# A change to a kernel

A Trainium2 kernel in raw Bass. Each change is traced through the code before it is run; then its result is given, and at the end why.

## The inputs

From the reference program:

~~~python
D_MODEL = 2048
BATCH = 1
SEQ = 256
DEPTH = 2
N_A_LAYERS = DEPTH // 2
N_B_LAYERS = DEPTH - N_A_LAYERS
RWKV_HEAD = 64
RWKV_HEADS = D_MODEL // RWKV_HEAD
D_DECAY_LORA = max(32, int(round(1.8 * D_MODEL ** 0.5 / 32)) * 32)
D_AAA_LORA = max(32, int(round(1.8 * D_MODEL ** 0.5 / 32)) * 32)
D_GATE_LORA = max(32, int(round(0.6 * D_MODEL ** 0.8 / 32)) * 32)
GN_EPS = 64e-5
MOBA_HEAD_DIM = 128
MOBA_HEADS = D_MODEL // MOBA_HEAD_DIM
MOBA_BLOCK = 256
MOBA_TOPK = 3
MOBA_Q_CHUNK = 32
NEG = -1e30
D_FF = ((8 * D_MODEL // 3 + 255) // 256) * 256
ALPHA = (2 * DEPTH) ** 0.25
BETA = (8 * DEPTH) ** -0.25
LN_EPS = 1e-5
kernel_name = "yoco_rwkv7_moba_deepnorm"
_drawn_inputs = setup_inputs
def setup_inputs(seed: int = 0) -> dict:
    key = jax.random.key(seed)
    ks = iter(jax.random.split(key, 40))
    f32 = jnp.float32
    D, F, H, N = D_MODEL, D_FF, RWKV_HEADS, RWKV_HEAD
    A, Bn = N_A_LAYERS, N_B_LAYERS
    HD = MOBA_HEADS * MOBA_HEAD_DIM
    def dense(shape, fan_in, scale=1.0):
        return jax.random.normal(next(ks), shape, f32) * (scale * fan_in ** -0.5)
    def noise(shape, s):
        return jax.random.normal(next(ks), shape, f32) * s
    ratio = jnp.arange(D, dtype=f32) / (D - 1)
    w0_base = -6.0 + 5.0 * ratio ** 0.85 + 0.5
    return {
        "x": jax.random.normal(next(ks), (BATCH, SEQ, D), f32),
        "a_mix": jax.random.uniform(next(ks), (A, 6, D), f32, 0.1, 0.9),
        "a_w_r": dense((A, D, D), D),
        "a_w_k": dense((A, D, D), D),
        "a_w_v": dense((A, D, D), D),
        "a_w_o": dense((A, D, D), D, BETA),
        "a_w0": w0_base[None, :] + noise((A, D), 0.1),
        "a_w1": dense((A, D, D_DECAY_LORA), D, 0.1),
        "a_w2": dense((A, D_DECAY_LORA, D), D_DECAY_LORA, 0.1),
        "a_a0": noise((A, D), 0.1),
        "a_a1": dense((A, D, D_AAA_LORA), D, 0.1),
        "a_a2": dense((A, D_AAA_LORA, D), D_AAA_LORA, 0.1),
        "a_g1": dense((A, D, D_GATE_LORA), D),
        "a_g2": dense((A, D_GATE_LORA, D), D_GATE_LORA),
        "a_k_k": 0.85 + noise((A, D), 0.02),
        "a_k_a": 1.0 + noise((A, D), 0.02),
        "a_r_k": -0.04 + noise((A, H, N), 0.02),
        "a_lnx_w": 1.0 + noise((A, D), 0.02),
        "a_lnx_b": noise((A, D), 0.02),
        "kv_w_k": dense((D, HD), D),
        "kv_w_v": dense((D, HD), D),
        "b_w_q": dense((Bn, D, HD), D),
        "b_w_o": dense((Bn, HD, D), HD, BETA),
        "ffn_w_gate": dense((DEPTH, D, F), D),
        "ffn_w_up": dense((DEPTH, D, F), D),
        "ffn_w_down": dense((DEPTH, F, D), F, BETA),
        "ln1_w": 1.0 + noise((DEPTH, D), 0.02),
        "ln1_b": noise((DEPTH, D), 0.02),
        "ln2_w": 1.0 + noise((DEPTH, D), 0.02),
        "ln2_b": noise((DEPTH, D), 0.02),
    }
def setup_inputs(seed=0):
    import zlib
    import numpy as np
    out = dict(_drawn_inputs(seed))
    spreads = {}
    factors = {'a_w1': 8.0,
     'a_w2': 8.0,
     'a_a0': 5.771,
     'a_a1': 8.0,
     'a_a2': 8.0,
     'a_k_k': 8.0,
     'a_k_a': 8.0,
     'a_r_k': 7.811,
     'a_lnx_w': 8.0,
     'a_lnx_b': 8.0}
    for name, (base, spread) in spreads.items():
        noise = np.random.default_rng([zlib.crc32(name.encode()), seed]).standard_normal(out[name].shape)
        drawn = base * np.exp(spread * noise) if base else spread * noise
        out[name] = __import__('jax').numpy.asarray(drawn.astype(out[name].dtype))
    for name, factor in factors.items():
        out[name] = (out[name] * factor).astype(out[name].dtype)
    return out
~~~

## The kernel

This version passes the check below. Parts that the changes do not touch are left out, as marked.

~~~python
from contextlib import ExitStack
import numpy as np
import concourse.bass as bass
from concourse import mybir
F32 = mybir.dt.float32
F32R = mybir.dt.float32r
ALU = mybir.AluOpType
ACT = mybir.ActivationFunctionType
AX = mybir.AxisListType
P = 128
D = 2048
T = 256
TT = T // P
KT = D // P
NB = 512
NJ = D // NB
FF = 5632
FT = FF // P
FB = FF // NB
# ... lines 20 to 25 stand in the diff
CJ = KT // KC
CF = FT // KC
LR = 96
LG = 256
HD = 64
CHUNK = 64
PAIRS = D // P
GROUPS = PAIRS // 2
# ... lines 34 to 94 left out
PH = {}
_c = _j = 0
for _name, _jobs, _per in (("proj", 10, CJ), ("wo", NJ, CJ), ("up0", 2 * FB, CJ), ("down0", NJ, CF), ("kvq", 12, CJ),
                           ("ao", NJ, CJ), ("up1", 2 * FB, CJ), ("down1", NJ, CF)):
    assert _c % RING == 0 and _j % 2 == 0
    PH[_name] = (_c, _j)
# ... lines 101 to 104 left out
class Count:
    def __init__(self, sem):
        self.sem, self.base, self.n = sem, 0, 0
    def up(self, ins):
        ins.then_inc(self.sem, 1)
# ... lines 110 to 112 left out
    def enter(self, i, per):
        self.start, self.per = self.n, per
        self.base = i * per + self.start
        self.n = 0
    def leave(self, trips):
        assert self.n == self.per, (self.n, self.per)
        self.base, self.n = 0, self.start + trips * self.per
def trunk(nc, x, rows, rwkv_rows, lora, w, consts, ln_rows, y):
    with ExitStack() as ctx:
        def sem(name):
            return ctx.enter_context(nc.semaphore(name))
# ... lines 124 to 136 left out
        raw = sb("raw", [P, RING, KC, NB])
# ... lines 138 to 145 left out
        ident = sb("ident", [P, P])
# ... lines 147 to 153 left out
        common = sb("common", [P, 36 * 256])
        hThi = sb("hThi", [P, FT, T], F32R)
        hTlo = sb("hTlo", [P, FT, T], F32R)
        ps = ctx.enter_context(nc.psum_tensor("ps", [P, 8, NB], F32))
        def carve(base, at, *shape):
            n = int(np.prod(shape))
            v = base[:, at:at + n]
            if len(shape) == 1:
                return v
            names = "abcd"[:len(shape)]
            return v.rearrange(f"p ({' '.join(names)}) -> p {' '.join(names)}", **{q: n for q, n in zip(names[:-1], shape[:-1])})
        KB = 256
# ... lines 166 to 197 left out
        def mask(at, *shape):
            return carve(masks, at - C_TI, *shape)
# ... lines 200 to 212 left out
        g2p = [tmp("rec2", 2, 2 * P) for _ in range(3)]
        E = carve(big, 36 * KB, 2, TT, 2 * P)
        BH = (A_, K_)
        rk = carve(big, 32 * KB, NB)
        ntmp = carve(big, 36 * KB, TT, NB)
        zf = carve(big, 104 * KB + KB // 2, WHOLE * KC, T)
        rawf = raw[:].rearrange("p s k n -> p s (k n)").rearrange("p s (k n) -> p s k n", k=FK)
        H = carve(common, 0, TT, D)
# ... lines 221 to 226 stand in the diff
        spare = alo.rearrange("p (s k m) t -> p s k (m t)", s=RING, k=KC)
        done = carve(held, 0, TT, D)
        done_k = [done[:, t, 0:KC * NB].rearrange("p (k n) -> p k n", k=KC) for t in range(TT)]
        held_hi = [spare[:, 0], spare[:, 2], done_k[0], carve(held, 32 * KB, KC, NB)]
        held_lo = [spare[:, 1], spare[:, 3], done_k[1], done[:, :, KC * NB:KC * NB + NB]]
        Kn = carve(big, 40 * KB, TT, D)
        Vn = carve(big, 56 * KB, TT, D)
        Qn = carve(big, 72 * KB, TT, D)
# ... lines 235 to 239 left out
        raw_landed = [sem(f"raw_landed{s}") for s in range(RING)]
        hi_done, split_done, chunk_used = sem("hi_done"), sem("split_done"), sem("chunk_used")
        bank_free = [sem("bank_free0"), sem("bank_free1")]
        x_in = [sem(f"x_in{b}") for b in range(NX)]
        warm_set = sem("warm_set")
        rows_in, lnrows_in, wa2_in, id_in = (sem(n) for n in ("rows_in", "lnrows_in", "wa2_in", "id_in"))
        lora1_in = [sem(f"lora1_in{q}") for q in range(NP)]
        lora1_step = sem("lora1_step")
        xt_made, xt_copied, xx_done, rows_made = (
            sem(n) for n in ("xt_made", "xt_copied", "xx_done", "rows_made"))
        lmix_done, lora1_made, lora1_copied, ones_set, lora2_made, lora2_copied = (
            sem(n) for n in ("lmix_done", "lora1_made", "lora1_copied", "ones_set", "lora2_made", "lora2_copied"))
        mix_done, mixhi_done, act_ready = sem("mix_done"), sem("mixhi_done"), sem("act_ready")
        dve_step = sem("dve_step")
        masks_in, h0_in, wb_in, cap_in = (sem(n) for n in ("masks_in", "h0_in", "wb_in", "cap_in"))
        cum_made, cum_read, decay_done, nat_done = (sem(n) for n in ("cum_made", "cum_read", "decay_done", "nat_done"))
        pc_made, pc_set = sem("pc_made"), sem("pc_set")
        ix_set, iz_made, iz_set, ixt_made, ixt_set, first_set, moved = (
            sem(n) for n in ("ix_set", "iz_made", "iz_set", "ixt_made", "ixt_set", "first_set", "moved"))
        y_centred, y_squared = sem("y_centred"), sem("y_squared")
        names = ("tr_made arT_set bkT_set g_made g_set av_made av_set uhw_made uhw_set "
                 "post_made s_made s_set y_made y_set")
        lq = [{n: sem(f"lane{s}_{n}") for n in names.split()} for s in range(2)]
        zz_done, idle_set, y_normed, pool_step = (sem(n) for n in ("zz_done", "idle_set", "y_normed", "pool_step"))
        parb_in, parw_in = ([sem(f"{n}{s}") for s in range(2)] for n in ("parb_in", "parw_in"))
        g2_in = [sem(f"g2_in{s}") for s in range(3)]
        bonus_set, last_z = sem("bonus_set"), sem("last_z")
        npar_in, rk_in, sq_asked, sq_done = (sem(n) for n in ("npar_in", "rk_in", "sq_asked", "sq_done"))
        fill_landed = [sem(f"fill_landed{s}") for s in range(RING)]
        fill_used, fill_copied = sem("fill_used"), sem("fill_copied")
        ix_turned, xt_kept = sem("ix_turned"), sem("xt_kept")
        nk_done = sem("nk_done")
        gate_made, gate_kept = sem("gate_made"), sem("gate_kept")
        z_tr, z_tr_done = sem("z_tr"), sem("z_tr_done")
        zt_kept, zhi_done, w_used = sem("zt_kept"), sem("zhi_done"), sem("w_used")
# ... lines 275 to 281 stand in the diff
        block = ctx.enter_context(nc.Block())
        @block.sync
        def _(sp):
            def chunk(c, s, src):
                if not isinstance(c, int) or c >= RING:
                    sp.wait_ge(split_done, c - (RING - 1))
                sp.dma_start(raw[:, s], src.rearrange("(k p) n -> p k n", p=P)).then_inc(raw_landed[s], 16)
            def stream(c0, mats, kt, col):
                for n, m in enumerate(mats):
                    for j in range(kt // KC):
                        c = n * (kt // KC) + j
                        chunk(c0 + c, c % RING, m[j * KC * P:(j + 1) * KC * P, col])
            def stream_first(c0, m, done):
                for ch in range(CJ):
                    rows = m[ch * KC * P:(ch + 1) * KC * P, 0:NB]
                    if c0 + ch in LANDED:
                        s = ch % RING
                        sp.wait_ge(raw_landed[s], (c0 // RING + 1) * 16)
                        sp.wait_ge(chunk_used, done)
                        sp.dma_start(land[:, ch - RING], rows.rearrange("(k p) n -> p k n", p=P)).then_inc(raw_landed[s], 16)
                    else:
                        chunk(c0 + ch, ch % RING, rows)
            def stream_next(c0, m, cs):
                for ch in range(CJ):
                    rows = m[ch * KC * P:(ch + 1) * KC * P, cs]
                    if ch < PLAIN:
                        sp.wait_ge(chunk_used, c0 - CJ + ch + 1)
                        sp.wait_ge(raw_landed[ch], ((c0 + ch) // RING) * 16)
                        sp.dma_start(raw[:, ch], rows.rearrange("(k p) n -> p k n", p=P)).then_inc(raw_landed[ch], 16)
                    else:
                        chunk(c0 + ch, ch % RING, rows)
            def blocks(c0, mats, kt, n, n0=0):
                per = len(mats) * kt // KC
                if per % RING:
                    with sp.Fori(0, n // 2) as i:
# ... lines 317 to 324 stand in the diff
            xv = x[0].rearrange("(t p) d -> p t d", p=P)
            for b in range(NX):
                cs = slice(XPIECES[b] * P, XPIECES[b + 1] * P)
                if b > 1:
                    sp.wait_ge(x_in[b - 2], 16)
                sp.dma_start(xn[:, :, cs], xv[:, :, cs]).then_inc(x_in[b], 16)
            sp.wait_ge(lora1_in[NP - 1], 48)
            stream(0, [w["k"]], KT, slice(0, NB))
# ... lines 333 to 336 left out
            def load_g2(g):
                if g >= 3:
                    sp.wait_ge(gate_made, g - 2)
                sp.dma_start(g2p[g % 3], lora["g2"][:, g * 2 * P:(g + 1) * 2 * P].rearrange("(k p) n -> p k n", p=P)).then_inc(g2_in[g % 3], 16)
            for n in range(LATE * KT // FK):
                if n == RING:
                    sp.wait_ge(chunk_used, PH["wo"][0])
# ... lines 344 to 347 left out
                if n < RING:
                    sp.wait_ge(split_done, PH["wo"][0] - RING + n + 1)
                else:
                    sp.wait_ge(fill_used, n - RING + 1)
                sp.dma_start(rawf[:, s], w["v"][ch * FK * P:(ch + 1) * FK * P, cs].rearrange("(k p) n -> p k n", p=P)).then_inc(fill_landed[s], 16)
            for g in range(3, GROUPS):
                load_g2(g)
            for g in range(WHOLE):
                sp.wait_ge(fill_used, LATE * KT // FK - RING + g + 1)
                sp.dma_start(raw[:, g], w["o"][g * KC * P:(g + 1) * KC * P, 0:NB].rearrange("(k p) n -> p k n", p=P)).then_inc(fill_landed[g], 16)
            for e, (b, ch) in enumerate(ZOUT):
                if e < RING:
                    sp.wait_ge(w_used, e + 1)
                chunk(PH["wo"][0] + e, e % RING, w["o"][ch * KC * P:(ch + 1) * KC * P, b * NB:(b + 1) * NB])
# ... lines 362 to 364 left out
            blocks(PH["up0"][0] + 2 * CJ, [w["gate"][0], w["up"][0]], KT, FB - 1, 1)
            blocks(PH["down0"][0], [w["down"][0]], FT, NJ)
# ... lines 367 to 371 left out
            for e, (b, ch) in enumerate(OUT):
                chunk(PH["ao"][0] + e, e % RING, w["ao"][ch * KC * P:(ch + 1) * KC * P, b * NB:(b + 1) * NB])
# ... lines 374 to 376 left out
            blocks(PH["up1"][0] + 2 * CJ, [w["gate"][1], w["up"][1]], KT, FB - 1, 1)
            blocks(PH["down1"][0], [w["down"][1]], FT, NJ)
            yv = y[0].rearrange("(t p) d -> p t d", p=P)
            for t in range(TT):
                for b in range(NJ):
                    cs = slice(b * NB, (b + 1) * NB)
                    sp.wait_ge(h_done, 3 * TT + t * NJ + b + 1)
                    sp.dma_start(yv[:, t, cs], Zn[:, t, cs]).then_inc(y_out, 16)
            sp.wait_ge(y_out, 16 * TT * NJ)
        @block.gpsimd
        def _(pool):
# ... lines 388 to 482 left out
            lnw = lambda n: ln_rows[n // 2, n % 2].partition_broadcast(P)
            def load_wb(n, ready, value):
                pool.wait_ge(ready, value)
                nc.gpsimd.dma_start(wb, lnw(n)).then_inc(wb_in, 16)
            def root(n, t):
                pool.wait_ge(var_set, n * TT + t + 1)
                nc.gpsimd.tensor_tensor(rstd[:, t:t + 1], var[:, t:t + 1], small[:, 0:1], ALU.pow).then_inc(root_set, 1)
# ... lines 490 to 497 stand in the diff
            nc.gpsimd.dma_start(cap, consts[:, C_CAP:C_END]).then_inc(cap_in, 16)
# ... lines 499 to 504 stand in the diff
                root(3, t)
        def half(n):
            return slice(n * CHUNK, (n + 1) * CHUNK)
        @block.tensor
        def _(pe):
            mm, tr = nc.tensor.matmul, nc.tensor.transpose
            def chunk(c, ch, parity, kt, hi, lo):
                s = (ch + (CF * parity if kt == FT else 0)) % RING
                pe.wait_ge(split_done, c + (ch + 1))
                for k2 in range(KC):
                    k = ch * KC + k2
                    for t in range(TT):
                        o, tok = ps[:, 2 * parity + t, :], slice(t * P, (t + 1) * P)
                        mm(o, hi[:, k, tok], whi[:, s, k2, :], start=(k == 0), stop=False)
                        mm(o, hi[:, k, tok], wlo[:, s, k2, :], start=False, stop=False)
                        last = mm(o, lo[:, k, tok], whi[:, s, k2, :], start=False, stop=(k == kt - 1))
                last.then_inc(chunk_used, 1)
            def job(c, u, parity, kt, hi, lo):
                pe.wait_ge(bank_free[parity], u + 1)
                for ch in range(kt // KC):
                    chunk(c, ch, parity, kt, hi, lo)
            def last_job(c, u, kt, hi, lo):
                per = kt // KC
                kept = 2 * RING if c + per == CHUNKS else RING
                pe.wait_ge(bank_free[1], u + 1)
                for ch in range(per - kept):
                    chunk(c, ch, 1, kt, hi, lo)
                for t in range(TT):
                    tok = slice(t * P, (t + 1) * P)
                    for ch in range(per - kept, per):
                        s = (ch + (CF if kt == FT else 0)) % RING
                        wh, wl = (held_hi[ch - per + kept], held_lo[ch - per + kept]) if ch < per - RING else (whi[:, s], wlo[:, s])
                        if t == 0:
                            pe.wait_ge(split_done, c + ch + 1)
# ... lines 539 to 550 left out
            def first_job(c, u, ready, ready0):
                pe.wait_ge(bank_free[0], u + 1)
                for ch in range(CJ):
                    pe.wait_ge(ready, ready0 + ch + 1)
                    chunk(c, ch, 0, KT, ahi, alo)
            def jobs(c0, j0, n, kt, hi, lo):
                per = kt // KC
                with pe.Fori(0, n // 2) as i:
                    for b in range(2):
                        job(i * (2 * per) + (c0 + b * per), i + j0 // 2, b, kt, hi, lo)
            def x_turned(g):
# ... lines 562 to 564 left out
                for k2 in range(KC):
                    for t in range(TT):
                        k = g * KC + k2
                        last = tr(ps[:, g % 3, k2 * T + t * P:k2 * T + (t + 1) * P], xn[:, t, k * P:(k + 1) * P], ident[:])
# ... lines 569 to 592 left out
            tr(ps[:, 3, 0:6 * KT], rowsn[0:6 * KT], ident[0:6 * KT, 0:6 * KT]).then_inc(rows_made, 1)
# ... lines 594 to 596 left out
            for k in range(KT):
# ... lines 598 to 600 left out
                if k == 1:
                    pe.wait_ge(lnrows_in, 16)
                    pe.wait_ge(bank_free[0], 1)
                    tr(ps[:, 3, 0:P], rowsl, ident[:]).then_inc(rows_made, 1)
            pe.wait_ge(xt_copied, KT // KC)
            for b in range(2):
                pe.wait_ge(bank_free[b], 1)
# ... lines 608 to 620 left out
            def at(g, a, h):
                return (4 * g + 2 * a + h) * HD
            def columns(g, a, h):
                return slice(at(g, a, h), at(g, a, h) + HD)
# ... lines 625 to 629 left out
            def transposes_of(g):
# ... lines 631 to 633 left out
                for a in range(2):
                    for t in range(TT):
                        j = 2 * a + t
                        last = tr(ps[:, 2, j * P:(j + 1) * P], E[:, 0, t, a * P:(a + 1) * P], ident[:])
                last.then_inc(pc_made, 1)
                for a, q in enumerate(lq):
# ... lines 640 to 644 left out
                    for t in range(TT):
                        tr(arT[:, 0, t], KN_[:, t, pairs], ident[:])
                        tr(arT[:, 1, t], R_[:, t, pairs], ident[:])
                    for n in range(2):
                        for t in range(TT):
                            last = tr(bkT[:, n, t], BH[n][:, t, pairs], ident[:])
# ... lines 651 to 742 left out
            def state(g, c, aside=None):
# ... lines 744 to 749 left out
                for a in (1, 0):
# ... lines 751 to 760 left out
                    at = P if c == 1 else P + CHUNK
# ... lines 762 to 794 left out
            def z_turned(g, bank):
# ... lines 796 to 799 left out
                for k2 in range(KC):
                    for t in range(TT):
                        k = g * KC + k2
                        last = tr(ps[:, bank, k2 * T + t * P:k2 * T + (t + 1) * P], R_[:, t, k * P:(k + 1) * P], ident[:])
                last.then_inc(z_tr, 1)
            part = [0]
            def out_parts(n):
                for _ in range(n):
# ... lines 808 to 811 left out
                    last = mm(ps[:, t, :], zf[:, KC * g + k2, t * P:(t + 1) * P], raw[:, g, k2, :], start=(g == 0 and k2 == 0), stop=False)
# ... lines 813 to 885 left out
            for b in range(2):
                pe.wait_ge(bank_free[b], 6)
# ... lines 888 to 920 left out
            def z_chunk(e):
                b, ch = ZOUT[e]
                if ch == 0:
                    pe.wait_ge(bank_free[b], j // 2 + 1)
                pe.wait_ge(z_tr_done, ZMADE[ch])
                pe.wait_ge(split_done, c + e + 1)
# ... lines 927 to 939 left out
            def normed_job(n, name):
                c, j = PH[name]
                def turned(t, b):
# ... lines 943 to 945 left out
                    for k2 in range(4):
                        k = 4 * b + k2
                        last = tr(ps[:, 4 + b, k2 * P:(k2 + 1) * P], Zn[:, t, k * P:(k + 1) * P], ident[:])
                    last.then_inc(ln_tr, 1)
                def plain(t, ch):
                    tok = slice(t * P, (t + 1) * P)
                    pe.wait_ge(ln_aff, (n * TT + t) * CJ + ch + 1)
                    pe.wait_ge(raw_landed[ch], (c // RING + 1) * 16)
                    for k2 in range(KC):
                        k = ch * KC + k2
                        last = mm(ps[:, t, :], hF[:, k, tok], raw[:, ch, k2, :], start=(k == 0), stop=False)
# ... lines 957 to 960 left out
                pe.wait_ge(bank_free[0], j // 2 + 1)
# ... lines 962 to 964 left out
                    turned(1, b)
                for ch in range(PLAIN):
                    plain(1, ch)
                for ch in range(PLAIN, CJ):
                    pe.wait_ge(ln_hi, n * CJ + ch - PLAIN + 1)
                    chunk(c, ch, 0, KT, ahi, alo)
                pe.wait_ge(ln_hi, (n + 1) * CJ)
                job(c + CJ, j // 2, 1, KT, ahi, alo)
# ... lines 973 to 990 stand in the diff
                for ch in range(CF):
# ... lines 992 to 999 stand in the diff
            normed_job(1, "kvq")
            jobs(PH["kvq"][0] + 2 * CJ, PH["kvq"][1] + 2, 6, KT, ahi, alo)
            c, j = PH["kvq"][0] + 2 * NJ * CJ, PH["kvq"][1] + 2 * NJ
            job(c, j // 2, 0, KT, ahi, alo)
            def heads_tr(i):
                pe.wait_ge(bank_free[i // 2 % 2], (j + i // 2) // 2 + 2)
                if i >= 2:
                    pe.wait_ge(pt_set, i - 1)
                for h in range(2):
                    hs = slice((2 * i + h) * P, (2 * i + h + 1) * P)
                    for n in range(4):
                        last = tr(ps[:, 4 + h, n * P:(n + 1) * P], (Qn, Kn)[n // 2][:, n % 2, hs], ident[:])
# ... lines 1012 to 1021 left out
            def probs_tr(i):
# ... lines 1023 to 1025 left out
                for h in range(2):
                    for n in range(3):
                        last = tr(ps[:, 4 + h, n * P:(n + 1) * P], Sm[i % 2][:, h, n * P:(n + 1) * P], ident[:])
# ... lines 1029 to 1041 left out
            def out_chunk(e):
                b, ch = OUT[e]
                if ch == 0:
                    pe.wait_ge(bank_free[b], PH["ao"][1] // 2 + 1)
                pe.wait_ge(olo_set, ch + 1)
                pe.wait_ge(split_done, PH["ao"][0] + e + 1)
# ... lines 1048 to 1055 left out
            def linear(p, n):
                b, ch = p // 2 + 1, p % 2 * 4 + n
                if ch == 0:
                    pe.wait_ge(bank_free[b % 2], (j + b) // 2 + 1)
                chunk(c + b * CJ, ch, b % 2, KT, ahi, alo)
# ... lines 1061 to 1091 left out
        def _(act):
            A = nc.scalar.activation
            def split_hi(c, u, n):
                for ch in range(n):
                    s = (c + ch if isinstance(c, int) else ch) % RING
                    act.wait_ge(raw_landed[s], ((c + ch) // RING + 1 if isinstance(c, int) else u + ch // RING + 1) * 16)
                    src = raw[:, s]
                    if isinstance(c, int) and c + ch in LANDED:
                        src = land[:, LANDED[c + ch]]
                        act.wait_ge(chunk_used, c + ch - LANDED[c + ch] - RING)
                    elif not isinstance(c, int) or c + ch >= RING:
                        act.wait_ge(chunk_used, c + (ch - RING + 1))
                    nc.scalar.copy(whi[:, s], src).then_inc(hi_done, 1)
            nc.scalar.dma_start(ident[:], consts[:, C_ID:C_ID + P]).then_inc(id_in, 16)
            nc.scalar.dma_start(rowsn[0:6 * KT], rows).then_inc(rows_in, 16)
            nc.scalar.dma_start(rowsl, ln_rows.rearrange("a b n (k p) -> (a b n k) p", p=P)).then_inc(lnrows_in, 16)
            for g in range(KT // KC):
                act.wait_ge(xt_made, g + 1)
                nc.scalar.copy(xT[:, g * KC:(g + 1) * KC, 1:T + 1], ps[:, g % 3, :].rearrange("p (k t) -> p k t", k=KC)).then_inc(xt_copied, 1)
                if g == 0:
                    act.wait_ge(rows_made, 1)
                    nc.scalar.copy(mixT[:], ps[:, 3, 0:6 * KT]).then_inc(bank_free[0], 1)
                elif g == 3:
                    act.wait_ge(rows_made, 2)
                    nc.scalar.copy(lnT[:], ps[:, 3, 0:P]).then_inc(bank_free[1], 1)
            split_hi(0, 0, RING - 1)
            A(nsmall[:, 1:2], ident[:, 0:1], ACT.Tanh)
# ... lines 1119 to 1122 left out
            A(hw[0:LR], ps[0:LR, 4, 0:T], ACT.Tanh).then_inc(lora1_copied, 1)
            act.wait_ge(lora1_made, 2)
            nc.scalar.copy(ha[0:LR], ps[0:LR, 5, 0:T]).then_inc(lora1_copied, 1)
            A(nsmall[:, 0:1], ident[:, 0:1], ACT.Sigmoid)
            act.wait_ge(lora1_made, 3)
            for m in range(2):
                A(hg[:, m], ps[:, 6 + m, 0:T], ACT.Sigmoid).then_inc(lora1_copied, 1)
            for n in range(2 * NJ):
                act.wait_ge(lora2_made, n + 1)
                dst = (L_, A_)[n // NJ][:, :, (n % NJ) * NB:(n % NJ + 1) * NB]
                A(dst, ps[:, LORA_BANKS[n % 3]:LORA_BANKS[n % 3] + 2, :], ACT.Sigmoid).then_inc(lora2_copied, 1)
                operand_hi(0, n)
            split_hi(RING - 1, 0, 1)
            def project(c0, n, dst, col=0):
                with act.Fori(0, n // 2) as i:
                    for b in range(2):
                        split_hi(i * (2 * CJ) + (c0 + b * CJ + RING), i * (2 * CJ // RING) + (c0 + b * CJ + RING) // RING, CJ)
                        act.wait_ge(chunk_used, i * (2 * CJ) + (c0 + (b + 1) * CJ))
                        nc.scalar.copy(dst[:, :, bass.ds(i * (2 * NB) + (col + b * NB), NB)], ps[:, 2 * b:2 * b + 2, :]).then_inc(bank_free[b], 1)
            def decays(g):
# ... lines 1143 to 1147 left out
                A(E[:, 0], ci, ACT.Exp)
                A(E[:, 1], ci, ACT.Exp, scale=-1.0).then_inc(cum_read, 1)
            def own_decays(g):
                cs = slice(g * 2 * P, (g + 1) * 2 * P)
                A(L_[:, :, cs], L_[:, :, cs], ACT.Exp, scale=DECAY).then_inc(decay_done, 1)
            def evacuate(c0, b, dst):
                act.wait_ge(chunk_used, c0 + (b + 1) * CJ)
                nc.scalar.copy(dst[:, :, b * NB:(b + 1) * NB], ps[:, 2 * (b % 2):2 * (b % 2) + 2, :]).then_inc(bank_free[b % 2], 1)
            def square(n):
                act.wait_ge(sq_asked, n + 1)
                A(ntmp, KN_[:, :, n * NB:(n + 1) * NB], ACT.Square).then_inc(sq_done, 1)
            def project_first(n, dst, squares):
                for b in range(NJ - 1 if n < 2 else SOLID):
                    c = (n * NJ + b) * CJ + RING
                    split_hi(c, c // RING, RING)
                    if b in squares:
                        square(squares[b])
                    if n < 2 or b < SOLID - 1:
                        split_hi(c + RING, c // RING + 1, RING)
# ... lines 1167 to 1170 left out
                if n < 2:
                    c = (n * NJ + NJ - 1) * CJ + RING
                    for g in range(CJ):
                        split_hi(c + g, (c + g) // RING, 1)
# ... lines 1175 to 1181 left out
            act.wait_ge(bank_free[0], 6)
            act.wait_ge(bank_free[1], 6)
# ... lines 1184 to 1223 left out
            def squares(g):
                act.wait_ge(y_centred, g + 1)
                A(y_sq, R_[:, :, g * 2 * P:(g + 1) * 2 * P], ACT.Square).then_inc(y_squared, 1)
# ... lines 1227 to 1312 left out
            split_hi(c, 0, 1)
            split_hi(c + 1, 0, 1)
            squares(GROUPS - 1)
            z_hi(6, z_bank(6))
            split_hi(c + 2, 0, 1)
            for g in range(WHOLE):
                z_hi(g, zf[:, KC * g:KC * (g + 1)])
            split_hi(c + 3, 0, 10)
            z_hi(7, z_bank(5))
            split_hi(c + 13, 0, len(ZOUT) + (NJ - 2) * CJ - 13)
            def quiet_jobs(c0, n, kt):
                per = kt // KC
                with act.Fori(0, n // 2 - 1) as i:
                    split_hi(i * (2 * per) + (c0 + RING), i * (2 * per // RING) + (c0 + RING) // RING, 2 * per)
                c = c0 + (n - 2) * per + RING
                split_hi(c, c // RING, 2 * per - RING)
            def norm_affine(n, c0):
                def affine(t):
                    for b in range(NJ):
                        act.wait_ge(ln_tr, (n * TT + t) * NJ + b + 1)
                        for k2 in range(4):
                            k = 4 * b + k2
                            ins = A(hF[:, k, t * P:(t + 1) * P], ps[:, 4 + b, k2 * P:(k2 + 1) * P], ACT.Identity,
# ... lines 1336 to 1343 left out
            def held_out():
                act.wait_ge(bank_free[0], (PH["down1"][1] + NJ - 2) // 2 + 2)
                for ch in range(CHUNKS - 2 * RING, CHUNKS):
                    s, late = ch % RING, ch >= CHUNKS - RING
                    act.wait_ge(raw_landed[s], (ch // RING + 1) * 16)
                    if late:
                        act.wait_ge(chunk_used, ch - 2 * RING + 1)
                    nc.scalar.copy(whi[:, s] if late else held_hi[ch - CHUNKS + 2 * RING], raw[:, s]).then_inc(hi_done, 1)
            def ffn(layer):
# ... lines 1353 to 1360 stand in the diff
                split_hi(c0 + RING + CJ, c0 // RING + 1 + CJ // RING, CJ)
                act.wait_ge(h_done, (1 if layer == 0 else 3) * TT)
                with act.Fori(0, FB - 1) as i:
# ... lines 1364 to 1378 stand in the diff
            c = PH["kvq"][0]
            split_hi(c + RING, c // RING + 1, CJ + 6)
            act.wait_ge(h_done, 2 * TT)
            for b in range(2):
                if b == 1:
                    split_hi(c + RING + CJ + 6, 0, 2)
                act.wait_ge(chunk_used, c + (b + 1) * CJ)
                nc.scalar.copy(Kn[:, :, b * NB:(b + 1) * NB], ps[:, 2 * b:2 * b + 2, :]).then_inc(bank_free[b], 1)
# ... lines 1387 to 1389 left out
            def keep_q(b):
                act.wait_ge(chunk_used, q0 + (b + 1) * CJ)
                nc.scalar.copy(Qn[:, :, b * NB:(b + 1) * NB], ps[:, 2 * (b % 2):2 * (b % 2) + 2, :]).then_inc(bank_free[b % 2], 1)
            def probs(i):
                sm, mx = Sm[i % 2], asm[i % 2]
                act.wait_ge(nm_set, i + 1)
                for h in range(2):
                    A(sm[:, h, 0:P], sm[:, h, 0:P], ACT.Exp, bias=mx[:, 0, 0, h:h + 1], scale=SCALE, accum_out=mx[:, 1, 0, h:h + 1])
                    last = A(sm[:, h, P:3 * P], sm[:, h, P:3 * P], ACT.Exp, bias=mx[:, 0, 1, h:h + 1], scale=SCALE, accum_out=mx[:, 1, 1, h:h + 1])
# ... lines 1399 to 1412 left out
            A(nsmall[:, 0:1], rstd[:, 0:1], ACT.Exp)
            split_hi(q0 + RING, 0, CJ)
            keep_q(0)
            for p in range(STEPS):
                ahead = q0 + CJ + 4 * p + RING
                split_hi(ahead, 0, 1)
                if p == 5:
                    hand_over(0)
                split_hi(ahead + 1, 0, 1)
# ... lines 1422 to 1425 left out
                split_hi(ahead + 2, 0, 1)
# ... lines 1427 to 1431 left out
                split_hi(ahead + 3, 0, 1)
# ... lines 1433 to 1437 left out
            split_hi(c, 0, 2)
            keep_pt(STEPS - 1)
            split_hi(c + 2, 0, 1)
            keep_out(STEPS - 1)
            split_hi(c + 3, 0, NJ * CJ - 8 - RING - 3)
# ... lines 1443 to 1446 left out
        def _(dve):
# ... lines 1448 to 1464 left out
            def split_lo(c, n, s0=0):
                for ch in range(n):
                    s = (s0 + ch) % RING
                    dve.wait_ge(hi_done, c + (ch + 1))
                    src = land[:, LANDED[c + ch]] if isinstance(c, int) and c + ch in LANDED else raw[:, s]
                    V.tensor_tensor(wlo[:, s], src, whi[:, s].bitcast(F32), ALU.subtract).then_inc(split_done, 1)
# ... lines 1471 to 1477 left out
            for k in range(KT):
                if k % KC == 0:
                    dve.wait_ge(xt_copied, k // KC + 1)
                    V.tensor_tensor(xxT[:, k:k + KC], xT[:, k:k + KC, 0:T], xT[:, k:k + KC, 1:T + 1], ALU.subtract).then_inc(xx_done, 1)
                    dve.wait_ge(xx_done, k // KC + 1)
                if k == 0:
                    dve.wait_ge(bank_free[0], 1)
# ... lines 1485 to 1489 left out
            split_lo(0, RING - 1)
# ... lines 1491 to 1499 left out
            def tail(n, g):
                dve.wait_ge(mixhi_done, n * (KT // KC) + g + 1)
                V.tensor_tensor(alo[:, g * KC:(g + 1) * KC], xxT[:, g * KC:(g + 1) * KC] if n == 2 else mtmp[:, g % 2],
                                ahi[:, g * KC:(g + 1) * KC].bitcast(F32), ALU.subtract).then_inc(act_ready, 1)
            def normalise(n, part):
# ... lines 1505 to 1513 left out
                if part == 0:
                    dve.wait_ge(bank_free[n % 2], 2 + n // 2)
# ... lines 1516 to 1526 left out
                elif part == 2:
                    then(V.scalar_tensor_tensor(out=ntmp, in0=b_, scalar=1.0, in1=k_a, op0=ALU.subtract, op1=ALU.mult))
# ... lines 1529 to 1532 left out
            def bonus(n):
                cs = slice(n * NB, (n + 1) * NB)
                dve.wait_ge(bank_free[n % 2], 4 + n // 2)
# ... lines 1536 to 1543 left out
            def quiet(c0, n, kt=KT):
                per = kt // KC
                with dve.Fori(0, n // 2) as i:
                    split_lo(i * (2 * per) + (c0 + RING), 2 * per)
            def splits(c0, b, asides, n=4):
                for part in range(n):
                    split_lo(c0 + b * CJ + RING + 2 * part, 2, 2 * part % RING)
# ... lines 1551 to 1554 left out
            def splits_and_mix(n, m):
                for g in range(CJ):
                    split_lo(n * NJ * CJ - CJ + RING + g, 1, g % RING)
# ... lines 1558 to 1566 left out
            split_lo(RING - 1, 1, RING - 1)
# ... lines 1568 to 1617 left out
            def state(g, c):
                at = P if c == 1 else P + CHUNK
                for a in (1, 0):
                    q = lq[a]
                    dve.wait_ge(q["s_made"], 2 * g + c)
                    V.tensor_scalar(S[:, a, c], ps[:, 4 + 2 * a + c % 2, at:at + CHUNK], PC[:, g % 3, a, c:c + 1], None,
                                    ALU.mult).then_inc(q["s_set"], 1)
            def group_norm(i, part):
# ... lines 1626 to 1636 left out
                elif part == 1:
                    V.tensor_tensor(heads(yv), heads(yv), per_head(gsm[:, 1]), ALU.subtract).then_inc(y_centred, 1)
# ... lines 1639 to 1703 left out
            def z_lo(g, src):
                k = slice(g * KC, (g + 1) * KC)
                dve.wait_ge(zhi_done, ZMADE[g])
                V.tensor_tensor(alo[:, k], src, ahi[:, k].bitcast(F32), ALU.subtract).then_inc(z_tr_done, 1)
# ... lines 1708 to 1719 left out
            split_lo(c, 1)
            group_norm(GROUPS - 1, 0)
            group_norm(GROUPS - 1, 1)
            split_lo(c + 1, 1, 1)
            z_lo(6, z_bank(6))
            split_lo(c + 2, 1, 2)
            for g in range(WHOLE):
                z_lo(g, zf[:, KC * g:KC * (g + 1)])
            for n in range(2, 6):
                split_lo(c + n + 1, 1, (n + 1) % RING)
                group_norm(GROUPS - 1, n)
            dve.wait_ge(y_normed, GROUPS)
            split_lo(c + 7, 1, 7 % RING)
            finish(GROUPS - 1)
            split_lo(c + 8, 5)
            z_lo(7, z_bank(5))
            def residual(c0, kt, n):
                per = kt // KC
                done = [c0 + (b + 1) * per for b in range(NJ)]
# ... lines 1739 to 1745 stand in the diff
                for b in range(NJ):
                    for ch in range(at, ends[b]):
                        s = ch % RING
                        e = ch - CHUNKS + 2 * RING
                        wh, wl = (held_hi[e], held_lo[e]) if 0 <= e < RING else (whi[:, s], wlo[:, s])
                        dve.wait_ge(hi_done, ch + 1)
                        V.tensor_tensor(wl, raw[:, s], wh.bitcast(F32), ALU.subtract).then_inc(split_done, 1)
                    at = ends[b]
# ... lines 1754 to 1759 left out
                    V.scalar_tensor_tensor(out=Zn[:, :, cs], in0=H[:, :, cs], scalar=ALPHA, in1=ps[:, 2 * (b % 2):2 * (b % 2) + 2, :],
                                           op0=ALU.mult, op1=ALU.add).then_inc(bank_free[b % 2], 1)
                    dve.wait_ge(bank_free[b % 2], (c_jobs[n] + b) // 2 + 2)
                    for t in range(TT):
                        V.bn_stats(stats[:, t, b, :], Zn[:, t, cs])
            def last_block(c0, kt, n, t):
# ... lines 1766 to 1774 left out
                elif t == 0:
                    ins.then_inc(split_done, 1)
                    dve.wait_ge(split_done, c_next + 1)
                else:
                    ins.then_inc(bank_free[1], 1)
                    dve.wait_ge(bank_free[1], (c_jobs[n] + NJ - 1) // 2 + 2)
                ins = V.bn_stats(stats[:, t, NJ - 1, :], Zn[:, t, cs])
                if c_next < CHUNKS and t:
                    ins.then_inc(split_done, 1)
                    dve.wait_ge(split_done, c_next + PLAIN)
# ... lines 1785 to 1788 left out
            def centred(n, t, b):
# ... lines 1790 to 1792 left out
                V.tensor_scalar(Zn[:, t, cs], Zn[:, t, cs], mv[:, t, 0:1], rstd[:, t:t + 1], ALU.subtract, ALU.mult).then_inc(xhat_done, 1)
            def split_act(n, g):
# ... lines 1795 to 1797 left out
                V.tensor_tensor(alo[:, k], hF[:, k], ahi[:, k].bitcast(F32), ALU.subtract).then_inc(ln_hi, 1)
            def norm(n, c_prev, kt, c0):
# ... lines 1800 to 1803 left out
                for ch in range(PLAIN, RING):
                    dve.wait_ge(raw_landed[ch], (c0 // RING + 1) * 16)
                    dve.wait_ge(chunk_used, c0 + ch - RING + 1)
                    then(V.tensor_copy(whi[:, ch], raw[:, ch]))
                split_lo(c0 + PLAIN, 1, PLAIN)
                split_act(n, PLAIN)
                split_lo(c0 + RING - 1, 1, RING - 1)
                split_act(n, RING - 1)
                for g in range(RING, CJ):
                    split_act(n, g)
                    split_lo(c0 + g, 1, g % RING)
# ... lines 1815 to 1824 left out
            def natural_and_split(n, c0):
                c = c0 + CJ
                for t in range(TT):
                    for j in range(2):
                        split_lo(c, 2, c % RING)
                        natural(n, t, j)
                        c += 2
                split_lo(c, c0 + RING + 2 * CJ - c, c % RING)
            def ffn(layer):
                c0, j0 = PH[f"up{layer}"]
                u0 = layer * FB
                def multiply(c_end, up_seen):
# ... lines 1837 to 1846 stand in the diff
                    multiply(c, i + (j0 // 2 + 2))
                    split_lo(c + RING, CJ)
# ... lines 1849 to 1855 stand in the diff
            ffn(0)
            residual(PH["down0"][0], FT, 1)
            norm(1, PH["down0"][0], FT, PH["kvq"][0])
            natural_and_split(1, PH["kvq"][0])
            quiet(PH["kvq"][0] + 2 * CJ, 6)
            q0 = PH["kvq"][0] + 2 * NJ * CJ
            def ahead(at):
                split_lo(q0 + at + RING, 1, at % RING)
# ... lines 1864 to 1885 left out
            def out_lo(i):
                dve.wait_ge(ohi_set, i + 1)
                V.tensor_tensor(alo[:, 2 * i:2 * i + 2], okept[:, i] if i < KEPT else ps[:, 6:8, 0:T],
                                ahi[:, 2 * i:2 * i + 2].bitcast(F32), ALU.subtract).then_inc(olo_set, 1)
            split_lo(q0 + RING, CJ)
            dve.wait_ge(cap_in, 16)
            for p in range(STEPS):
                at = CJ + 4 * p
                keep_qkt(p)
                ahead(at)
                if p == 5:
                    out_lo(0)
                ahead(at + 1)
                if p == 5:
                    out_lo(1)
                ahead(at + 2)
# ... lines 1902 to 1905 left out
                ahead(at + 3)
# ... lines 1907 to 1919 left out
            for t in range(TT):
                last_block(PH["down1"][0], FT, 3, t)
                for b in range(NJ):
                    cs = slice(b * NB, (b + 1) * NB)
                    V.scalar_tensor_tensor(out=Zn[:, t, cs], in0=Zn[:, t, cs], scalar=mv[:, t, 0:1], in1=wb_last[:, 0, cs],
                                           op0=ALU.subtract, op1=ALU.mult).then_inc(xhat_done, 1)
# ... lines 1926 to 1932 left out
def kernel(**inputs):
# ... lines 1934 to 1943 left out
    rows = give("mix_rows", i["a_mix"][0].reshape(6 * KT, P))
# ... lines 1945 to 1947 left out
    w = {"r": give("w_r", i["a_w_r"][0]), "k": give("w_k", i["a_w_k"][0]), "v": give("w_v", i["a_w_v"][0]), "o": give("w_o", i["a_w_o"][0]),
         "kv_k": give("kv_k", i["kv_w_k"]), "kv_v": give("kv_v", i["kv_w_v"]), "q": give("w_q", i["b_w_q"][0]), "ao": give("w_ao", i["b_w_o"][0]),
         "gate": give("w_gate", i["ffn_w_gate"]), "up": give("w_up", i["ffn_w_up"]), "down": give("w_down", i["ffn_w_down"])}
# ... lines 1951 to 1953 left out
    trunk(nc, x, rows, rwkv_rows, lora, w, c, ln, y)
    return run(nc, [arrays], core_ids=[0]).results[0]["y"]
~~~

## The check

Each version is built for the chip and then run in the instruction-level simulator with its race detector on. The run must end, and the outputs must be finite and agree with the reference within bounds. A version can fail by a data race, a semaphore race, a deadlock, NaN or inf, wrong values, a read of memory that it has not written, or a refusal by the build. The simulator fills memory that was never written with NaN and refuses most reads of bytes that still belong to an earlier tile.

## Change 1, to the kernel above

~~~diff
--- before.py
+++ after.py
@@ -20,6 +20,7 @@
 KC = 2
 RING = 4
 PLAIN = 2
+BEHIND = 8
 SOLID = 2
 FK = 4
 FU = FK * 2
@@ -221,6 +222,8 @@
         Zn = carve(common, 16 * KB, TT, D)
         hF = carve(a2t, KT * T, KT, T)
         gtmp = carve(common, 32 * KB, TT, NB)
+        hB = carve(common, 16 * KB, 16, TT, 32)
+        hR = carve(common, 20 * KB, 4, 4, TT, 32)
         wb = carve(big, 40 * KB, 2, D)
         wb_last = carve(a2t, 0, 2, D)
         land = carve(big, 88 * KB, PLAIN, KC, NB)
@@ -275,7 +278,7 @@
         tile_done = sem("tile_done")
         var_set, root_set, half_set = (sem(n) for n in ("var_set", "root_set", "half_set"))
         xhat_done, ln_tr, ln_aff, ln_hi, h_done = (sem(n) for n in ("xhat_done", "ln_tr", "ln_aff", "ln_hi", "h_done"))
-        h_tr, hhi_done, hlo_done = (sem(n) for n in ("h_tr", "hhi_done", "hlo_done"))
+        h_blocked, h_landed, hhi_done, hlo_done = (sem(n) for n in ("h_blocked", "h_landed", "hhi_done", "hlo_done"))
         qk_tr, qkt_set, s_made, nm_set, p_set, p_normed, pt_made, pt_set, o_made, o_kept, ohi_set, olo_set, s_read = (
             sem(n) for n in ("qk_tr", "qkt_set", "s_made", "nm_set", "p_set", "p_normed", "pt_made", "pt_set", "o_made", "o_kept", "ohi_set", "olo_set", "s_read"))
         y_out = sem("y_out")
@@ -317,8 +320,10 @@
                         for b in range(2):
                             for j in range(kt // KC):
                                 c = b * (kt // KC) + j
-                                chunk(i * (2 * per) + (c0 + c), c % RING,
-                                      mats[0][j * KC * P:(j + 1) * KC * P, bass.ds(i * (2 * NB) + (n0 + b) * NB, NB)])
+                                rows = mats[0][j // 2 * 4 * P:(j // 2 + 1) * 4 * P, bass.ds(i * (2 * NB) + (n0 + b) * NB, NB)]
+                                sp.wait_ge(split_done, i * (2 * per) + (c0 + c) - (RING - 1))
+                                sp.dma_start(raw[:, c % RING], rows.rearrange("(p k) n -> p k n", k=4)[:, j % 2 * KC:(j % 2 + 1) * KC]
+                                             ).then_inc(raw_landed[c % RING], 16)
                 else:
                     with sp.Fori(0, n) as i:
                         stream(i * per + c0, mats, kt, bass.ds(i * NB + n0 * NB, NB))
@@ -490,8 +495,15 @@
             load_wb(0, z_tr, KT // KC)
             nc.gpsimd.memset(small[:, 0:1], -0.5).then_inc(half_set, 1)
             pool.wait_ge(half_set, 1)
+            def turn_hidden(i):
+                pool.wait_ge(h_blocked, i + 1)
+                for a in range(4):
+                    for q in range(4):
+                        nc.gpsimd.dma_start(hR[32 * q:32 * (q + 1), a], hB[32 * a:32 * (a + 1), 4 * q:4 * (q + 1)]).then_inc(h_landed, 16)
             for t in range(TT):
                 root(0, t)
+            for i in range(FB):
+                turn_hidden(i)
             root(1, 0)
             load_wb(1, chunk_used, PH["kvq"][0])
             root(1, 1)
@@ -499,6 +511,8 @@
             load_wb(2, qk_tr, STEPS)
             for t in range(TT):
                 root(2, t)
+            for i in range(FB, 2 * FB):
+                turn_hidden(i)
             pool.wait_ge(chunk_used, PH["down1"][0])
             nc.gpsimd.dma_start(wb_last, lnw(3)).then_inc(wb_in, 16)
             for t in range(TT):
@@ -973,18 +987,10 @@
             def ffn(layer):
                 c0, j0 = PH[f"up{layer}"]
                 u0 = layer * FB
-                def h_transposes(i):
-                    pe.wait_ge(bank_free[1], i + (j0 // 2 + 2 - u0))
-                    for f in range(4):
-                        for t in range(TT):
-                            last = tr(ps[:, 4 + f // 2, (f % 2) * T + t * P:(f % 2) * T + (t + 1) * P], gtmp[:, t, f * P:(f + 1) * P], ident[:])
-                    last.then_inc(h_tr, 1)
                 normed_job(2 * layer, f"up{layer}")
                 with pe.Fori(0, FB - 1) as i:
                     job(i * (2 * CJ) + (c0 + 2 * CJ), i + (j0 // 2 + 1), 0, KT, ahi, alo)
-                    h_transposes(i + u0)
                     job(i * (2 * CJ) + (c0 + 3 * CJ), i + (j0 // 2 + 1), 1, KT, ahi, alo)
-                    pe.wait_ge(hlo_done, i + (u0 + 1))
                 c, j = PH[f"down{layer}"]
                 pe.wait_ge(hlo_done, u0 + FB - 1)
                 pe.wait_ge(bank_free[0], j // 2 + 1)
@@ -992,8 +998,6 @@
                     if ch == CF - KC:
                         pe.wait_ge(hlo_done, u0 + FB)
                     chunk(c, ch, 0, FT, hThi, hTlo)
-                    if ch == 1:
-                        h_transposes(u0 + FB - 1)
                 job(c + CF, j // 2, 1, FT, hThi, hTlo)
                 last_two(c + 2 * CF, j + 2, FT, hThi, hTlo)
             ffn(0)
@@ -1353,8 +1357,9 @@
                 c0, _ = PH[f"up{layer}"]
                 u0 = layer * FB
                 def hidden_hi(i, f0):
-                    act.wait_ge(h_tr, i + 1)
-                    A(hThi[:, f0, :], ps[:, 4:6, :].rearrange("p a (k t) -> p (a k) t", k=2), ACT.Copy).then_inc(hhi_done, 1)
+                    act.wait_ge(h_landed, i * 256 + 256)
+                    A(hThi[:, f0, :].rearrange("p f (t a j) -> p f t a j", t=TT, a=4), hR.rearrange("p a f t j -> p f t a j"),
+                      ACT.Copy).then_inc(hhi_done, 1)
                 split_hi(c0 + RING, c0 // RING + 1, CJ)
                 act.wait_ge(chunk_used, c0 + CJ)
                 A(gtmp, ps[:, 0:2, :], ACT.Silu).then_inc(bank_free[0], 1)
@@ -1364,15 +1369,15 @@
                     c = i * (2 * CJ) + (c0 + 2 * CJ)
                     u = i * (2 * CJ // RING) + (c0 + 2 * CJ) // RING
                     split_hi(c + RING, u + 1, CJ)
-                    act.wait_ge(h_tr, i + (u0 + 1))
+                    act.wait_ge(h_blocked, i + (u0 + 1))
                     act.wait_ge(chunk_used, c + CJ)
                     A(gtmp, ps[:, 0:2, :], ACT.Silu).then_inc(bank_free[0], 1)
                     hidden_hi(i + u0, bass.ds(i * 4, 4))
                     split_hi(c + (RING + CJ), u + (1 + CJ // RING), CJ)
                 c = PH[f"down{layer}"][0] + RING
-                split_hi(c, c // RING, 1)
+                split_hi(c, c // RING, BEHIND)
                 hidden_hi(u0 + FB - 1, slice((FB - 1) * 4, FB * 4))
-                split_hi(c + 1, c // RING, NJ * CF - RING - 1 - layer * 2 * RING)
+                split_hi(c + BEHIND, c // RING, NJ * CF - RING - BEHIND - layer * 2 * RING)
             norm_affine(0, PH["up0"][0])
             ffn(0)
             norm_affine(1, PH["kvq"][0])
@@ -1739,7 +1744,7 @@
                 if n in (0, 2):
                     order = (ZOUT, OUT)[n // 2]
                     done = [c0 + 1 + max(e for e, (b, _) in enumerate(order) if b == 0)] + [c0 + len(order) + m * per for m in range(3)]
-                at = c0 + RING + {0: 9, 1: 1, 2: 2 * CJ - RING, 3: 1}[n]
+                at = c0 + RING + {0: 9, 1: BEHIND, 2: 2 * CJ - RING, 3: BEHIND}[n]
                 ends = [n + RING for n in done[:3]] + done[3:]
                 if n in (0, 2):
                     ends[0] -= 1
@@ -1837,10 +1842,15 @@
                     dve.wait_ge(bank_free[0], up_seen)
                     dve.wait_ge(chunk_used, c_end)
                     V.tensor_tensor(gtmp, gtmp, ps[:, 2:4, :], ALU.mult).then_inc(bank_free[1], 1)
+                    dve.wait_ge(bank_free[1], up_seen + 1)
+                    for t in range(TT):
+                        last = V.transpose(hB[:, :, t], gtmp[:, t].rearrange("p (q i f) -> p q f i", q=4, f=4))
+                    last.then_inc(h_blocked, 1)
                 def hidden_lo(i, f0):
                     dve.wait_ge(hhi_done, i + 1)
-                    V.tensor_tensor(hTlo[:, f0, :], ps[:, 4:6, :].rearrange("p a (k t) -> p (a k) t", k=2),
-                                    hThi[:, f0, :].bitcast(F32), ALU.subtract).then_inc(hlo_done, 1)
+                    V.tensor_tensor(hTlo[:, f0, :].rearrange("p f (t a j) -> p f t a j", t=TT, a=4), hR.rearrange("p a f t j -> p f t a j"),
+                                    hThi[:, f0, :].bitcast(F32).rearrange("p f (t a j) -> p f t a j", t=TT, a=4),
+                                    ALU.subtract).then_inc(hlo_done, 1)
                 natural_and_split(2 * layer, c0)
                 with dve.Fori(0, FB - 1) as i:
                     c = i * (2 * CJ) + (c0 + 2 * CJ)
@@ -1849,7 +1859,7 @@
                     hidden_lo(i + u0, bass.ds(i * 4, 4))
                     split_lo(c + (RING + CJ), CJ)
                 multiply(c0 + FB * 2 * CJ, j0 // 2 + FB + 1)
-                split_lo(PH[f"down{layer}"][0] + RING, 1)
+                split_lo(PH[f"down{layer}"][0] + RING, BEHIND)
                 hidden_lo(u0 + FB - 1, slice((FB - 1) * 4, FB * 4))
             residual(PH["wo"][0], KT, 0)
             norm(0, PH["wo"][0], KT, PH["up0"][0])
~~~

### Trace

1. Hunks in order.
- `BEHIND = 8` is new.
- `hB` is floats 4096..5119 of `common` and `hR` is 5120..6143. `Zn` is 4096..8191, so both lie on `Zn[:, 0]`.
- Semaphore `h_tr` goes; `h_blocked` and `h_landed` come.
- SP `blocks`, branch `per % RING`: `w["down"]` rows are regrouped as `(p k)`, k=4.
- Pool: `turn_hidden`, 16 DMAs hB→hR per call, 11 calls per layer.
- PE: `h_transposes` and the in-loop `hlo_done` wait go.
- ACT: `hidden_hi` reads `hR` after `h_landed`; `gtmp` reuse waits on `h_blocked`; split order uses `BEHIND`.
- DVE: `residual` start offsets; `multiply` gains a wait on `bank_free[1]`, two `V.transpose` and an increment; `hidden_lo` reads `hR`; the splits before the last `hidden_lo` become 8.

2. Is the feature permutation consistent? The transpose input is `"p (q i f) -> p q f i"`, so feature = 128q+4i+f. After 32x32 block transposes, hB[32a+i, 4q+f, t, j] = gtmp[token 128t+32a+j, feature 128q+4i+f]. The DMA `hR[32 * q:32 * (q + 1), a]` from `hB[32 * a:..., 4 * q:4 * (q + 1)]` gives partition p=32q+i, feature 4p+f. `hThi` block f then holds feature 4p+f of its group of 512. The weight chunk j takes rows 512*(j//2)+4p+k with k from 2*(j%2), and the PE uses k = 2*ch+k2. For ch=3, k2=1: k=7, group 1, f=3; weight j=3: group 1, k=3. They agree. For j=21 the rows are 5120..5631, inside 5632. Only down takes this branch: per=22, 22%4=2, whereas the up phase has 16.

3. Who owns the `Zn` bytes meanwhile? The last printed Zn reads before FFN are the PE turns and DVE `natural_and_split`. The first `hB` write follows `natural_and_split` in the DVE queue, and a `chunk_used` wait that comes after the PE turns. The next Zn write is `residual`, after the last `hidden_lo`, which waited `hhi_done`, which followed `h_landed`. The `hB` and `hR` readers are done. This closes.

4. Is hB or hR overwritten early? In the DVE loop the order is multiply(i), split_lo, hidden_lo(i), split_lo, multiply(i+1). hidden_lo(i) waits `hhi_done` i+1, which needs the full `h_landed`, so the DMAs have read hB before multiply(i+1). Pool's batch i+1 waits `h_blocked` i+2, later in the strict FIFO that the Trainium skill's TensorE page states for VectorE. This closes.

5. Can different increments meet `h_landed`? 16 DMAs × 16 = 256 per trip, and the wait is `i * 256 + 256`. Batch i+1 is not issued until after hidden_lo(i). Only the full sum satisfies the wait; the skill's DMA page warns of partial counts from shared semaphores, and here every increment is needed. The last value is 22*256 = 5632.

6. Are the operands legal? `hR.rearrange("p a f t j -> p f t a j")` has strides f 64, t 32, a 256, j 1; f and t merge into stride 32, count 8, leaving three free dims. The outputs are contiguous in f, t, a, j. The Trainium skill lists tensor_tensor as three 3-D patterns, which this fits once merged; whether the builder merges is not printed. The transpose input is [P,4,4,32] against [P,16,32], with equal element counts; acceptance is not printed either. The DMAs touch SBUF only and run 1 KiB per partition. These remain some risk.

7. The new DVE wait: `dve.wait_ge(bank_free[1], up_seen + 1)`, after `V.tensor_tensor(gtmp, ...).then_inc(bank_free[1], 1)`. It is meant to cover the read of gtmp by the transpose. What value does bank_free[1] hold there? Setup gives 1, from the copy of `lnT`. Each odd job adds 1 when evacuated. PH: proj has 10 jobs, wo has 4, so up0 starts at j0=14. Odd jobs 1,3,...,13 are seven, so bank_free[1] = 8 before pair 0. The multiply of pair 0 makes it 9.

8. up_seen on that call: the loop calls `multiply(c, i + (j0 // 2 + 2))`, so at i=0 it is 7+2 = 9. It is first used on bank_free[0]: setup 1, even jobs 0..12 seven, silu of pair 0 one more, giving 9. That matches. The new wait therefore asks bank_free[1] >= 10 while the value is 9.

9. Could an unprinted increment have added one more to bank 1? Compare the constants of the passing code. `residual` increments `bank_free[b % 2]` and then waits `(c_jobs[n] + b) // 2 + 2` to guard its own Zn write before `bn_stats`; for wo b=1 that is 11//2+2 = 7 = 1 + six odd jobs. `last_block` for wo waits (10+3)//2+2 = 8 in the same way. With a standing extra count these waits would be met before the write completed and would guard nothing; the skill's VectorE page says a same-engine read after write does need its semaphore. The removed PE line gives a second witness: `bank_free[1], i + (j0 // 2 + 2 - u0)` with i including u0 is 9 for pair 0, the value at which gtmp was taken as multiplied. So the value after multiply is up_seen, not up_seen + 1.

10. Who could supply the tenth increment? ACT in the FFN increments only bank_free[0] with its silu. PE never increments it. DVE would do so in multiply(1), which stands behind this wait in the same queue. Follow the others: PE runs gate job 1 as far as its splits allow. ACT waits `h_blocked` >= 1 before the next silu. Pool waits `h_blocked` >= 1. `h_blocked` comes from the transpose behind the stuck wait. SP waits on `split_done`, which DVE no longer raises. The cycle is closed.

11. Middle and last trips would be the same: at i=5 the value is 14 against 15; the last call has up_seen 7+11+1 = 19, value 19 against 20. The wait is one too high at every trip, and the first one stops the kernel.

12. Remaining places. `BEHIND`: ACT and DVE both take 8 chunks before the last hidden pair. These need `chunk_used` up to down+8, and PE can run there because it holds only at ch == CF-KC = 20 for the last group. `residual` starts at c0+RING+8, matching the 8 already split. Removed waits: the in-loop `hlo_done` guarded no bank that is still used, since PSUM banks 4 and 5 are no longer written in the loop. These close.

13. Weighing: the mapping, aliasing and DMA counts hold. The build's acceptance of the 5-dim views and the unequal transpose shapes is uncertain but possible. The wait `bank_free[1] >= up_seen + 1` cannot be met at the first FFN block on any schedule. Forecast: the kernel stops with all engines waiting, a deadlock.

Verdict before the run: it deadlocks (chance of passing: 4 in 100).

### Result

The version deadlocked.

~~~text
DeadlockException: Deadlock detected!
simulate(): machine quiescent with 31 timeline(s) still parked — deadlock:
  core 0 I-13468: parked on SemWait { wait: SyncWait { sync_type: semaphore, id: 100, ant_name: Some("raw_landed0"), wait_mode: sem_ge_reg, wait_value: None, wait_reg: Some("Activation_tmp_13464") }, receive_overhead_ns: 4 }
  core 0 I-16353: parked on SemWait { wait: SyncWait { sync_type: semaphore, id: 108, ant_name: Some("bank_free1"), wait_mode: sem_ge_reg, wait_value: None, wait_reg: Some("DVE_tmp_16350") }, receive_overhead_ns: 7 }
  core 0 I-2106: parked on SemWait { wait: SyncWait { sync_type: semaphore, id: 229, ant_name: Some("h_blocked"), wait_mode: sem_ge_imm, wait_value: Some(1), wait_reg: None }, receive_overhead_ns: 8 }
  core 0 I-538: parked on SemWait { wait: SyncWait { sync_type: semaphore, id: 105, ant_name: Some("split_done"), wait_mode: sem_ge_reg, wait_value: None, wait_reg: Some("SP_tmp_535") }, receive_overhead_ns: 0 }
  core 0 I-7806: parked on SemWait { wait: SyncWait { sync_type: semaphore, id: 105, ant_name: Some("split_done"), wait_mode: sem_ge_reg, wait_value: None, wait_reg: Some("PE_tmp_7803") }, receive_overhead_ns: 29 }
[cut]
~~~

## Trying a fix

Steps 7 to 9 of the trace found this fault. The DVE line parked on `bank_free1` is the new wait for `up_seen + 1`, 10 where `multiply` leaves 9; the line with `h_blocked` and value 1 is its consequence. A repair of this wait must ask for exactly this multiply's own increment, `up_seen`.

~~~diff
--- before.py
+++ after.py
@@ -1843,5 +1843,5 @@
                     dve.wait_ge(chunk_used, c_end)
                     V.tensor_tensor(gtmp, gtmp, ps[:, 2:4, :], ALU.mult).then_inc(bank_free[1], 1)
-                    dve.wait_ge(bank_free[1], up_seen + 1)
+                    dve.wait_ge(bank_free[1], up_seen)
                     for t in range(TT):
                         last = V.transpose(hB[:, :, t], gtmp[:, t].rearrange("p (q i f) -> p q f i", q=4, f=4))
~~~

Before each multiply `bank_free[1]` stands at `up_seen - 1`, and its increment makes `up_seen`: 9 to 19 in the first layer, 30 to 40 in the second. The wait is met each time and still orders the write of `gtmp` before the transposes. The build has already accepted the views. What remains is that the new transposes, the 16 DMAs per trip and the regrouped weights have not yet run, so a hidden race or wrong order is possible but unlikely. Chance of passing: 86 in 100.

The patched version passed the check.

The run confirms that `up_seen` is reachable at every trip of both layers and that the new transposes, DMAs and regrouped weights give right values in the simulator (the patched version was not run on a chip). The patch cures the fault: the wait still orders the write of `gtmp` before the transposes, and no part of the change is given up. No other printed wait needs the same mending.

## Why change 1 failed

A wait for an engine's own write must ask for a count that cannot be reached without that write and can be reached without a later instruction of the same queue. Here only `up_seen` is both: any higher count needs a later instruction of the DVE. Before the change the PE's wait in `h_transposes` guarded the product in `gtmp`. A chip would hang too (not run), since no engine can supply the missing increment.

The trace in hindsight. The forecast was right. Steps 7 and 8 decided it, and steps 9 and 11 recount correctly.

Step 10 is false in one place: "ACT waits `h_blocked` >= 1 before the next silu". ACT does not get that far. `split_hi(c + RING, u + 1, CJ)` stands before that wait, and the message parks ACT on `raw_landed0`. The cycle holds without it.

Step 7's total rests partly on evacuations in left-out lines, which step 9 supported through other waits. The patched version keeps the five-dimensional views, the transpose shapes, the feature mapping and the aliasing on `Zn`; its pass settles the doubts of step 6 for the build and the simulator.

To carry over. When a wait is added on a semaphore that the preceding instruction of the same engine increments, count that semaphore's setup and earlier increments to the first trip, and check two things: the semaphore cannot reach the target without that instruction, and it can reach the target without any later instruction of the waiting engine. Where no other engine adds to the semaphore meanwhile, the target is the value just after that instruction.
